# A change to a kernel

A Trainium2 kernel in raw Bass. Each change is traced through the code before it is run; then its result is given, and at the end why.

## The inputs

From the reference program:

~~~python
D_MODEL = 1024
BATCH = 1
SEQ = 256
DEPTH = 2
CHUNK = 64
Q_BLOCK = 128
HEAD_DIM = 64
N_HEADS_TOTAL = D_MODEL // HEAD_DIM
N_HEADS_B = N_HEADS_TOTAL // 4
N_HEADS_A = (N_HEADS_TOTAL - N_HEADS_B) // 2
N_HEADS_C = N_HEADS_TOTAL - N_HEADS_A - N_HEADS_B
DIFF_QK_DIM = HEAD_DIM // 2
DIFF_V_DIM = HEAD_DIM
WIDTH_A = N_HEADS_A * HEAD_DIM
WIDTH_B = N_HEADS_B * DIFF_V_DIM
WIDTH_C = N_HEADS_C * HEAD_DIM
B_QK_WIDTH = N_HEADS_B * 2 * DIFF_QK_DIM
D_MIX = WIDTH_A + WIDTH_B + WIDTH_C
IN_COLS = 3 * WIDTH_A + 2 * B_QK_WIDTH + WIDTH_B + 3 * WIDTH_C
LEFT_CHUNKS = 8
BAND = (LEFT_CHUNKS + 1) * CHUNK
REL_CLIP = 128
D_FF = 2816
NORM_EPS = 1e-6
NEG_INF = -1e30
FFN_RESIDUAL_WEIGHT = 0.5
MEM_LEN = 256
NSA_HEADS = 8
NSA_GROUPS = 2
NSA_HEAD_DIM = 64
CMP_BLOCK = 32
CMP_STRIDE = 16
CMP_HIDDEN = 4 * NSA_HEAD_DIM
SEL_BLOCK = 64
N_SEL = 16
WINDOW = 512
NSA_QBLOCK = 64
FORCE_SCORE = 1e4
GLA_HEADS = 4
GLA_HEAD_DK = 64
GLA_HEAD_DV = 128
GLA_RANK = 16
GLA_TAU = 16.0
def setup_inputs(seed=0):
    out = dict(first_inputs(seed))
    for name, value in second_inputs(seed + 1).items():
        if name != "x":
            out[name + "_2"] = value
    return out
def setup_inputs(seed=0):
    import zlib
    import numpy as np
    out = dict(_drawn_inputs(seed))
    spreads = {}
    factors = {'diff_lambda_q1': 3.687,
     'diff_lambda_k1': 8.0,
     'mem_2': 2.956,
     'ln_mix_2': 8.0,
     'b_merge_2': 8.0,
     'nsa_q_norm_2': 8.0,
     'nsa_k_norm_2': 8.0,
     'cmp_pe_2': 30.772,
     'gla_b_gate_2': 8.0,
     'gla_norm_2': 8.0,
     'mem_norm_2': 8.0,
     'mem_w_kv_2': 2.824,
     'mem_q_norm_2': 8.0,
     'mem_k_norm_2': 8.0,
     'ln_mlp_2': 5.934}
    for name, (base, spread) in spreads.items():
        noise = np.random.default_rng([zlib.crc32(name.encode()), seed]).standard_normal(out[name].shape)
        drawn = base * np.exp(spread * noise) if base else spread * noise
        out[name] = jnp.asarray(drawn.astype(out[name].dtype))
    for name, factor in factors.items():
        out[name] = (out[name] * factor).astype(out[name].dtype)
    return out
~~~

## The kernel

This version passes the check below. Parts that the changes do not touch are left out, as marked.

~~~python
import math
from collections import Counter
from contextlib import ExitStack
from dataclasses import dataclass
from typing import Any
import numpy as np
import concourse.bass as bass
from concourse import mybir
F32 = mybir.dt.float32
F32R = mybir.dt.float32r
I32 = mybir.dt.int32
ALU = mybir.AluOpType
ACT = mybir.ActivationFunctionType
AX = mybir.AxisListType
P = 128
S = 256
# ... lines 17 to 39 left out
LEVELS = (128, 64, 32, 16, 8, 4, 2, 1)
SCORE, TURNED, OUT = (4, 5), 6, 7
# ... lines 42 to 47 left out
def mix1_order():
    order, work = [], []
# ... lines 50 to 84 left out
def mix2_work():
    windows, prep, mem, memory_in, gla, nsa = (
# ... lines 87 to 113 left out
def mix2_order():
    order, merges, work = [], 0, mix2_work()
# ... lines 116 to 164 left out
SEMAPHORES = (
# ... lines 166 to 172 left out
    "qkt", "qk", "score", "mn", "exp", "prob", "pturn", "pt", "o", "rowtile",
    "lsub", "logw", "w",
    "lamp", "lame", "ob_read", "ob_sq", "ob", "obt", "y1hi", "y1lo",
    "z_nk", "z_mk", "z_mv", "z_nq", "z_mq", "z_gr", "z_z3", "z_gqk", "z_gv", "z_cmp", "z_merge",
# ... lines 177 to 180 left out
    "glt", "glow", "gate", "gabs", "gsig", "gsum", "diff", "decay", "eb", "gread", "att", "go", "og",
# ... lines 182 to 185 left out
def memory(nc, T, stack):
# ... lines 187 to 191 left out
    return Memory(
# ... lines 193 to 199 left out
        big=sb("big", [P, 12904]),
# ... lines 201 to 204 left out
        consts=sb("consts", [P, 1024]),
        special=sb("special", [P, 5888]),
        extra=sb("extra", [P, 2048]),
        small=sb("small", [P, 512]),
        psum=stack.enter_context(nc.psum_tensor("psum", [P, 8, 512], F32)),
    )
class Views:
    def __init__(self, M):
        big, special, extra, consts, small = M.big, M.special, M.extra, M.consts, M.small
        at = [0]
# ... lines 215 to 218 left out
        self.ident = consts[:, 0:128]
        self.tri = consts[:, 128:256]
        self.ones = consts[:, 256:384]
        self.ones2 = consts[:, 256:512]
        self.strict = consts[:, 512:640]
        self.causal = consts[:, 640:896]
        self.cmp_table = consts[:, 896:928].rearrange("p (m n) -> p m n", m=MT)
# ... lines 226 to 231 stand in the diff
        self.work_post = tiles(big[:, 4096:6144])
        self.x_cells = (cell(2), cell(2), cell(2))
        self.scale = self.x_cells[2]
        self.f_cells = (cell(2), cell(2), cell(2), cell(2))
        self.eps = cell(1)
# ... lines 237 to 241 left out
        self.trig_flat = extra[:, 1872:1920]
        self.trig = self.trig_flat.rearrange("p (f m i) -> p f m i", f=2, m=3)
        self.hid = [extra[:, 512 + 128 * i:640 + 128 * i] for i in range(3)]
        self.stat = [[cell(8) for _ in range(3)] for _ in range(2)]
        self.z1 = tiles(big[:, 0:6144])
        self.post = [big[:, 6144 + 1024 * i:7168 + 1024 * i] for i in range(3)]
        self.band = big[:, 9216:10752].rearrange("p (h k) -> p h k", h=NA)
# ... lines 249 to 261 left out
        self.masks = self.masks_flat.rearrange("p (i q) -> p i q", i=8)
# ... lines 263 to 271 left out
        self.znq = tiles(big[:, 0:2048])
        self.zz = tiles(big[:, 2048:2640])
        self.gqk = tiles(big[:, 2640:3664])
        self.gv = tiles(big[:, 3664:4688])
        self.gr = tiles(big[:, 4688:5712])
        self.mq = tiles(big[:, 5712:6736])
        self.merge = tiles(big[:, 6736:12880])
        self.windows = [big[:, 6736 + 512 * kv:7248 + 512 * kv] for kv in range(2)]
# ... lines 280 to 299 stand in the diff
        self.pc = extra[:, 1312:1568]
        self.pct = extra[:, 1568:1824]
        self.gates = extra[:, 1824:1872].rearrange("p (m c) -> p m c", m=MT)
        self.glow = self.pct[0:16, :]
        self.kcn = extra[0:32, 1920:1984]
        self.tmp32 = extra[0:32, 1984:2048]
# ... lines 306 to 312 left out
        self.dests = {"nk": self.znq[:, :, 512:1024], "nq": self.znq[:, :, 0:512], "mq": self.mq, "z3": self.zz,
                      "gqk": self.gqk, "gv": self.gv, "mk": M.memkv[:, :, 0:512], "mv": M.memkv[:, :, 512:1024]}
    def qk_jobs(self, kind, M):
# ... lines 316 to 326 left out
        if kind == "gla":
            return [(self.gqk, P * i, self.gla_q[i], 0.125) for i in range(2)] + [
                (self.gqk, 256 + P * i, self.gla_k[i], 1.0) for i in range(2)]
        return [(self.znq, 512, M.kT[:, 0, :], 1.0), (self.znq, 640, M.kT[:, 1, :], 1.0)] + [
            (self.znq, P * j, M.qT[:, j, :], -0.125) for j in range(4)]
def sp_program(M, V, sem, landed):
# ... lines 333 to 337 left out
        slot, slot_hi = c % RING, c % RING_HI
# ... lines 339 to 369 left out
    for layer in range(L):
# ... lines 371 to 379 left out
    for layer in range(L):
        while n["piece"] < L * PIECES1 + layer * PIECES2 + 8:
            piece()
        for kv in range(2):
            if kv:
                sp.wait_ge(sem["z_nk"], layer + 1)
            for i, target in enumerate(V.w1[kv]):
                piece()
                sp.dma_start(target, T["w1"][layer, kv, i]).then_inc(sem[f"w1_{kv}"], 16)
# ... lines 389 to 395 left out
    block, at = divmod(c, PIECES1) if c < L * PIECES1 else divmod(c - L * PIECES1, PIECES2)
# ... lines 397 to 402 left out
        slot, slot_hi = c % RING, c % RING_HI
# ... lines 404 to 409 left out
def pe_program(M, V, sem):
    pe, psum, hi, lo = M.nc.tensor, M.psum, M.hi, M.lo
    h_hi, h_lo, y_hi, y_lo, soft, qT, kT = M.h_hi, M.h_lo, M.y_hi, M.y_lo, M.soft, M.qT, M.kT
    n = Counter()
    free = {0: None, 1: None, "turned": None, "out": None}
    def nxt(name, k=1):
        n[name] += k
        return n[name]
    def wait_free(bank):
        if free[bank]:
            pe.wait_ge(sem[free[bank][0]], free[bank][1])
# ... lines 421 to 424 left out
    def strip_piece(c, j, a_hi, a_lo, bank, feats=None):
        pe.wait_ge(sem["lo"], c + 1)
        slot, slot_hi = c % RING, c % RING_HI
# ... lines 428 to 437 left out
        slot, slot_hi = c % RING, c % RING_HI
# ... lines 439 to 443 left out
    def rows(c, kt, a_hi, a_lo, bank, start, stop=False):
# ... lines 445 to 456 left out
    def last_rows(c, kts, a_hi, a_lo, bank, turn, ylo={}):
# ... lines 458 to 490 left out
        slot, slot_hi = c % RING, c % RING_HI
# ... lines 492 to 503 left out
    def feed_forward(c, strips, gated, n0, turn_next):
        kts = 2 if gated else 4
        def project(c, s):
            second = s == n0 + 1
            if not second:
                pe.wait_ge(sem["prod"], s - (s == n0 + 2))
            for j in range(4):
                strip_piece(c + j, j, h_hi, h_lo, 2 if second else 0)
        def turn(s):
            bank = 4 if s == n0 else 2
            pe.wait_ge(sem["prod"], s + 1)
# ... lines 515 to 520 left out
            t.then_inc(sem["turned"], 1)
# ... lines 522 to 539 left out
        order = [(strips - s) % 2 * kts + i for s in ((2, 1) if gated else (1,)) for i in range(kts)]
# ... lines 541 to 550 left out
    def turn_blocks(slot, cols, last_value):
        pe.wait_ge(sem["prob"], nxt("prob"))
        wait_free("turned")
# ... lines 554 to 567 left out
        bank = SCORE[slot]
        pe.matmul(psum[:, bank, 0:P], q[:, 0:P], k[:, 0:P], start=True, stop=True)
        pe.matmul(psum[:, bank, P:P + S], q[:, P:S], k, start=True, stop=True).then_inc(sem["score"], 1)
        free[slot] = ("mn", nxt("mn", 2))
    def mix1(layer, c0, turn_next):
        turned_qk = {}
        def diff_score(u):
# ... lines 575 to 578 left out
            for j in range(2):
                r = slice(32 * (2 * (h % 2) + j), 32 * (2 * (h % 2) + j) + 32)
                if j:
                    pe.wait_ge(sem["rowtile"], nxt("rowtile"))
                t = pe.matmul(psum[:, SCORE[slot], j * S:j * S + keys], qT[r, h // 2, m * P:m * P + P],
                              kT[r, h // 2, 0:keys], start=True, stop=True)
                t.then_inc(sem["score" if j else "rowtile"], 1)
            free[slot] = ("mn", nxt("mn", 2))
        def diff_out(u):
# ... lines 588 to 592 left out
            for i in range(m + 1):
                t = pe.matmul(psum[:, OUT, (4 * m + h) * 64:(4 * m + h) * 64 + 64], soft[:, slot, 1, i * P:i * P + P],
                              V.z1[:, i, QKV_B + 512 + 64 * h:QKV_B + 576 + 64 * h], start=i == 0, stop=i == m,
                              skip_group_check=True)
            t.then_inc(sem["o"], 1)
        def stick_score(u):
            half, slot = slice(64 * (u % 2), 64 * (u % 2) + 64), u % 2
# ... lines 600 to 606 left out
        def stick_turn(u):
            a = soft[:, u % 2, 0, 0:384]
            pe.wait_ge(sem["prob"], nxt("prob"))
            wait_free("turned")
            pe.matmul(psum[:, TURNED, 0:384], V.tri, a, start=True, stop=False, skip_group_check=True)
            pe.matmul(psum[:, TURNED, P:S], V.ones, a[:, S:384], start=False, stop=True,
                      skip_group_check=True).then_inc(sem["pturn"], 1)
# ... lines 614 to 622 left out
        for step in mix1_order():
# ... lines 624 to 635 left out
            elif what == "unit":
                kind, t = step[1:]
                units = 8 if kind == "diff" else 6
                if t < units:
# ... lines 640 to 643 left out
                    else:
                        half = slice(64 * (t % 2), 64 * (t % 2) + 64)
# ... lines 646 to 660 left out
            elif what == "diff_norm" and step[1] == 2:
                pe.wait_ge(sem["ob"], layer + 1)
                wait_free("turned")
                for i in range(2):
                    for m in range(MT):
                        t = pe.transpose(psum[:, TURNED, i * S + m * P:i * S + m * P + P],
                                         V.ob[:, m * S + i * P:m * S + i * P + P], V.ident)
                t.then_inc(sem["obt"], 1)
                free["turned"] = ("y1lo", nxt("y1lo"))
# ... lines 670 to 676 left out
            elif what == "half":
# ... lines 678 to 684 left out
    def mix2(layer, c0, turn_next):
# ... lines 686 to 698 left out
        def mem_score(u):
# ... lines 700 to 702 left out
            for m in range(MT):
                for k in range(2):
                    t = pe.matmul(psum[:, SCORE[slot], m * S + k * P:m * S + k * P + P], qT[:, u, m * P:m * P + P],
                                  kT[:, u, k * P:k * P + P], start=True, stop=True)
            t.then_inc(sem["score"], 1)
            free[slot] = ("mn", nxt("mn", 2))
        def mem_out(u):
# ... lines 710 to 712 left out
                pe.wait_ge(sem["z_mv"], layer + 1)
            wait_free("out")
            for k in range(2):
                t = pe.matmul(psum[:, OUT, 0:S], M.memkv[:, k, 512 + P * u:640 + P * u],
                              soft[:, slot, 1, k * S:k * S + S], start=k == 0, stop=k == 1)
# ... lines 718 to 754 stand in the diff
            if i == 0:
                pe.wait_ge(sem["z_gqk"], layer + 1)
                turn_qk("gla")
                ready_qk["gla"] = n["qk"]
                pe.wait_ge(sem["z_z3"], layer + 1)
                wait_free("turned")
                for m in range(MT):
                    t = pe.transpose(psum[0:16, TURNED, m * P:m * P + P], V.zz[:, m, 280:296], V.ident)
                t.then_inc(sem["glt"], 1)
                free["turned"] = ("glow", layer + 1)
            elif i == 1:
                pe.wait_ge(sem["glow"], layer + 1)
                wait_free(0)
                for k in range(2):
                    t = pe.matmul(psum[:, SCORE[0], k * S:k * S + S], V.w_gate[:, k * P:k * P + P], V.glow, start=True,
                                  stop=True, skip_group_check=True)
                t.then_inc(sem["gate"], 1)
                free[0] = ("gabs", layer + 1)
            elif i >= 6:
# ... lines 774 to 778 left out
                for k in range(2):
                    for m in range(MT):
                        col = (2 * pair + k) * P
                        t = pe.transpose(psum[:, SCORE[pair], k * S + m * P:k * S + m * P + P],
                                         V.gqk[:, m, col:col + P], V.ident)
                t.then_inc(sem["gt"], 1)
                free[pair] = ("y2lo", nxt("y2lo"))
        def nsa_step(i):
            h4 = V.hid[0].rearrange("p (k e n) -> p k e n", k=2, e=2)
            if i == 0:
# ... lines 789 to 796 stand in the diff
                pe.wait_ge(sem["cdve"], 8 * layer + 3)
                wait_free("turned")
                for e in range(2):
                    t = pe.matmul(psum[0:32, TURNED, 0:64], h4[:, 0, e, :], V.w2[:, 0, e, :], start=e == 0,
                                  stop=e == 1)
                t.then_inc(sem["cpe"], 1)
                free["turned"] = ("cdve", 8 * layer + 4)
            elif i == 4:
                pe.wait_ge(sem["cdve"], 8 * layer + 6)
                wait_free("turned")
                wait_free(0)
                pe.transpose(psum[:, TURNED, 64:96], V.kb, V.ident[0:32, 0:32])
                for e in range(2):
                    t = pe.matmul(psum[:, SCORE[0], 0:64], V.hid_rep[:, e, :], V.w2[:, 1, e, :], start=e == 0,
                                  stop=e == 1)
                t.then_inc(sem["cpe"], 1)
                free["turned"] = free[0] = ("cdve", 8 * layer + 7)
# ... lines 814 to 817 left out
        def nsa_score(u):
            if u == 0:
# ... lines 820 to 822 left out
                for m in range(MT):
                    for j in range(4):
                        t = pe.matmul(psum[:, SCORE[0], m * P + 32 * j:m * P + 32 * j + 32],
                                      qT[:, j, m * P:m * P + P], V.kbd, start=True, stop=True, skip_group_check=True)
                t.then_inc(sem["score"], 1)
                free[0] = ("cmin", layer + 1)
                return
            j, b, g = (u - 1) // 4, (u - 1) // 2 % 2, (u - 1) % 2
            half = slice(64 * g, 64 * g + 64)
            causal_score(u % 2, qT[half, j, :], kT[half, b, :], ready_qk["nsa"])
        def nsa_turn(u):
            if u == 0:
                pe.wait_ge(sem["cprob"], layer + 1)
                wait_free("turned")
                for m in range(MT):
                    t = pe.transpose(psum[:, TURNED, m * P:m * P + P], V.pc[:, m * P:m * P + P], V.ident)
                t.then_inc(sem["cturn"], 1)
                free["turned"] = ("cpt", layer + 1)
                return
            turn_blocks(u % 2, BLOCKS, ("pt", n["pt"] + 1 + (u > 1)))
        def nsa_out(u):
# ... lines 844 to 848 left out
            if b == 0 and g == 0:
                pe.wait_ge(sem["cpt"], layer + 1)
                pe.matmul(psum[:, OUT, col:col + S], V.vb[:, j * P:j * P + P], V.pct, start=True, stop=False,
                          skip_group_check=True)
            pe.wait_ge(sem["pt"], nxt("pt"))
            causal_out(u % 2, 64 * g, V.zz[:, :, b * P + 64 * g:b * P + 64 * g + 64], col, False, True)
            if b == 1 and g == 1:
                free["out"] = ("y2lo", nxt("y2lo"))
        for step in mix2_order():
# ... lines 858 to 873 left out
            elif what == "cmp":
                kv, j = step[1:]
                if j == 0:
                    pe.wait_ge(sem["wsum"], 2 * layer + kv + 1)
                    pe.wait_ge(sem[f"w1_{kv}"], 64 * layer + 64)
                if kv == 0 and j == 0:
# ... lines 880 to 887 stand in the diff
                free["out"] = ("z_cmp", layer + 1)
            elif what == "windows":
                kv = step[1]
                pe.wait_ge(sem["doubled"], layer + 1)
                pe.wait_ge(sem["xlo"], 8 * n["feats"])
                wait_free(kv)
                for g in range(2):
                    for m in range(MT):
                        col = ((m * 2 + kv) * 2 + g) * 128
                        t = pe.transpose(psum[:, SCORE[kv], g * S + m * P:g * S + m * P + P],
                                         V.doubled[:, col:col + 128], V.ident)
                t.then_inc(sem["wt"], 1)
                free[kv] = ("wsum", nxt("wsum"))
# ... lines 901 to 915 left out
                    mem_out(t - 2)
            elif what == "gla":
                gla_step(step[1])
            elif what == "decay" and step[2] == 3:
# ... lines 920 to 927 stand in the diff
                nsa_step(step[1])
            elif what == "nsa_unit":
                t = step[1]
                if t < NSA_UNITS:
# ... lines 932 to 936 left out
            elif what == "rows":
# ... lines 938 to 943 left out
                if b == 1 and i == 0:
                    for bank in (0, 1, "turned", "out"):
# ... lines 946 to 967 left out
    for layer in range(L):
# ... lines 969 to 974 left out
    for layer in range(L):
# ... lines 976 to 980 left out
def act_program(M, V, sem, landed):
    act, psum, T = M.nc.scalar, M.psum, M.T
# ... lines 983 to 985 left out
    def nxt(name, k=1):
        n[name] += k
        return n[name]
    def own(instruction):
        instruction.then_inc(sem["act"], 1)
        act.wait_ge(sem["act"], nxt("act"))
# ... lines 992 to 999 left out
        slot, slot_hi = c % RING, c % RING_HI
# ... lines 1001 to 1010 left out
    def feature_tile(gain, out_hi, banks, m):
        toks = slice(m * P, m * P + P)
        for pair, bank in enumerate(banks):
# ... lines 1014 to 1045 left out
        own(act.activation(t, ss, ACT.Ln, scale=1.0 / D, bias=V.eps))
# ... lines 1047 to 1063 left out
    def feed_forward(c, strips, gated, n0, rstd, once=None):
# ... lines 1065 to 1067 left out
        def project(c, s):
# ... lines 1069 to 1074 left out
            if s:
                act.wait_ge(sem["prod"], s)
# ... lines 1077 to 1080 left out
        def turn(c, s):
            bank = 4 if s == n0 else 2
            out = y_hi[:, (s - n0) % 2 * kts:(s - n0) % 2 * kts + kts, :]
            act.wait_ge(sem["turned"], s + 1)
# ... lines 1085 to 1107 left out
    def turn_qk(kind):
        for i, (_, _, target, scale) in enumerate(V.qk_jobs(kind, M)):
            act.wait_ge(sem["qkt"], nxt("qkt"))
            act.activation(target, psum[:, SCORE[i % 2], 0:S], ACT.Copy, scale=scale).then_inc(sem["qk"], 1)
# ... lines 1112 to 1127 left out
    def mix1(layer, c0, rstd):
# ... lines 1129 to 1137 left out
        for step in mix1_order():
# ... lines 1139 to 1151 left out
            elif what == "unit":
# ... lines 1153 to 1165 left out
                if 0 <= t - 2 < units:
                    o, u = nxt("o"), t - 2
                    if kind != "diff" and u % 2:
                        kt = (0 if kind == "band" else 5) + u // 2
                        col = S * (u // 2 % 2)
                        high_part(y_hi[:, kt, :], psum[:, OUT, col:col + S], ("o", o), "y1hi")
# ... lines 1172 to 1177 left out
            elif what == "diff_norm" and step[1] == 2:
                high_part(flat(y_hi[:, 3:5, :]), psum[:, TURNED, :], ("obt", layer + 1), "y1hi")
            elif what == "rows":
                round_piece(c0 + 24 + step[1] + AHEAD)
            elif what == "half" and step[1:] == (0, 0):
                round_piece(c0 + 24 + KD - 4 + AHEAD)
            elif what == "half" and step[1:] == (0, 3):
                rest = last_rows(c0 + 24 + KD - 4, 4, 0, True)
        return c0 + 24 + KD, rest
    def mix2(layer, c0, rstd):
# ... lines 1188 to 1213 left out
        def gla_step(i):
            if i == 0:
                turn_qk("gla")
            elif i == 2:
                zt, ab = V.gla_z, V.gla_sum
                act.wait_ge(sem["gabs"], layer + 1)
                own(act.activation(ab, zt, ACT.Abs))
# ... lines 1221 to 1227 stand in the diff
                                       accum_out=V.cells8[0][:, k:k + 1])
                t.then_inc(sem["ss"], 1)
            elif i == 5:
                rsqrt(V.cells8)
            elif i >= 6:
                pair = i - 6
                kts = slice(4 + 2 * pair, 6 + 2 * pair)
                high_part(flat(y_hi[:, kts, :]), psum[:, SCORE[pair], :], ("gt", nxt("gt")), "y2hi", V.gla_gain)
        for step in mix2_order():
# ... lines 1237 to 1239 left out
            elif what == "memory_in":
                m = step[1]
                if m == MT:
                    m_rstd = rsqrt(V.m_cells)
                    continue
# ... lines 1245 to 1249 left out
            elif what == "take":
                i = step[1]
                name = names[i]
                if name in ("mk", "nq", "mq", "gqk"):
                    act.wait_ge(sem["used"], piece["strip", i, 3] + 1)
                    act.wait_ge(sem["rstd"], m_rstd if name == "mk" else rstd)
# ... lines 1256 to 1262 stand in the diff
                    t.then_inc(sem["z_gr"], 1)
                    exp_and_ln()
            elif what == "prep" and step[1] == 0:
                act.wait_ge(sem["z_nq"], layer + 1)
                act.wait_ge(sem["z_nk"], layer + 1)
# ... lines 1268 to 1274 left out
            elif what == "mem_unit":
# ... lines 1276 to 1278 left out
                if 0 <= t - 2 < 4:
                    high_part(y_hi[:, Y2_TILE[2] + t - 2, :], psum[:, OUT, 0:S], ("o", nxt("o")), "y2hi")
            elif what == "gla":
                gla_step(step[1])
            elif what == "decay":
                hp, i = step[1:]
                if i in (1, 2):
                    e = V.decays[i - 1]
# ... lines 1287 to 1302 left out
            elif what == "nsa_unit":
# ... lines 1304 to 1310 left out
                if 1 <= u < NSA_UNITS:
                    o, j = nxt("o"), (u - 1) // 4
                    if u % 4 == 0:
                        col = S * (j % 2)
                        high_part(y_hi[:, Y2_TILE[0] + j, :], psum[:, OUT, col:col + S], ("o", o), "y2hi")
# ... lines 1316 to 1353 left out
    for layer in range(L):
# ... lines 1355 to 1369 left out
    for layer in range(L):
# ... lines 1371 to 1380 left out
def dve_program(M, V, sem):
    dve, psum, x = M.nc.vector, M.psum, M.x
# ... lines 1383 to 1386 left out
    def nxt(name, k=1):
        n[name] += k
        return n[name]
# ... lines 1390 to 1392 left out
    def own(instruction):
        instruction.then_inc(sem["dve"], 1)
        dve.wait_ge(sem["dve"], nxt("dve"))
# ... lines 1396 to 1403 left out
    def variance(cells, width):
        ss = cells[0]
        dve.tensor_scalar(ss, ss, 1.0 / width, EPS, ALU.mult, ALU.add).then_inc(sem["var"], 1)
# ... lines 1407 to 1409 left out
    def feature_tile(gain, out_hi, out_lo, banks, m):
        toks = slice(m * P, m * P + P)
        for pair, bank in enumerate(banks):
# ... lines 1413 to 1438 left out
    def row_add(bank, m):
# ... lines 1440 to 1443 left out
        for half in range(2):
            w = slice(512 * half, 512 * half + 512)
            dve.scalar_tensor_tensor(x[:, m, w], psum[:, bank + 2 * m + half, :], y, x[:, m, w], ALU.mult,
                                     ALU.add).then_inc(sem["x"], 1)
# ... lines 1448 to 1454 left out
    def add_plain(bank, m, done):
        dve.wait_ge(sem[done[0]], done[1])
        for half in range(2):
            w = slice(512 * half, 512 * half + 512)
            dve.tensor_tensor(x[:, m, w], x[:, m, w], psum[:, bank + 2 * m + half, :], ALU.add).then_inc(sem["x"], 1)
    def feed_forward(c, strips, gated, n0, rstd, gain, once=None):
# ... lines 1461 to 1464 left out
        def product(s):
            bank = 2 if s == n0 + 1 else 0
            dve.wait_ge(sem["silu"], s + 1)
            if s:
                dve.wait_ge(sem["turned"], s)
# ... lines 1470 to 1474 left out
            t.then_inc(sem["prod"], 1)
# ... lines 1476 to 1515 left out
    def take_turned(slot, width):
# ... lines 1517 to 1519 left out
        dve.tensor_copy(soft[:, slot, 1, 0:width], psum[:, TURNED, 0:width]).then_inc(sem["pt"], 1)
# ... lines 1521 to 1524 left out
    def mix1(layer, c0, rstd):
# ... lines 1526 to 1538 left out
        def finish(kind, u):
# ... lines 1540 to 1542 left out
            elif kind == "diff":
# ... lines 1544 to 1553 left out
                dve.scalar_tensor_tensor(prob[:, 0:keys], prob[:, S:S + keys], V.c_ratio[slot][:, 0:1],
                                         prob[:, 0:keys], ALU.mult, ALU.add).then_inc(sem["prob"], 1)
# ... lines 1556 to 1564 left out
        def turn(kind, u):
# ... lines 1566 to 1572 left out
            dve.tensor_tensor(soft[:, slot, 1, 0:384], V.lb[slot], psum[:, TURNED, 0:384],
                              ALU.add).then_inc(sem["logw"], 1)
# ... lines 1575 to 1585 left out
        def diff_norm(i):
            if i == 0:
                dve.wait_ge(sem["o"], n["o"])
                dve.tensor_tensor(o3, psum[:, OUT, :].rearrange("p (g d) -> p g d", d=64),
                                  V.r0.unsqueeze(2).broadcast_to((P, 8, 64)), ALU.mult).then_inc(sem["ob_read"], 1)
# ... lines 1591 to 1637 left out
    def mix2(layer, c0, rstd):
# ... lines 1639 to 1644 left out
        def windows(i):
            kv = i
# ... lines 1647 to 1691 left out
        def mem_unit(t):
# ... lines 1693 to 1704 left out
            if 0 <= t - 2 < 4:
# ... lines 1706 to 1708 left out
                low_part(y_lo[:, kt, :], psum[:, OUT, 0:S], y_hi[:, kt, :], "y2hi", "y2lo")
            if t < 4:
                normalise(t % 2, ((0, S), (S, S)), None)
        def gla_step(i):
            f3, r3 = (a.rearrange("p m (h d) -> p (m h) d", h=4) for a in (V.gqk, V.gr))
            zt, ab = V.gla_z, V.gla_sum
            if i == 0:
                dve.wait_ge(sem["masks"], 16)
                dve.wait_ge(sem["glt"], layer + 1)
                dve.tensor_copy(V.glow, psum[0:16, TURNED, 0:S]).then_inc(sem["glow"], 1)
            elif i == 1:
                dve.wait_ge(sem["gate"], layer + 1)
                for k in range(2):
                    t = dve.tensor_scalar(zt[:, k, :], psum[:, SCORE[0], k * S:k * S + S], V.b_gate[:, k:k + 1], None,
                                          ALU.add)
                t.then_inc(sem["gabs"], 1)
            elif i == 2:
                dve.wait_ge(sem["gsig"], layer + 1)
                own(dve.scalar_tensor_tensor(zt, zt, 0.0, ab, ALU.min, ALU.subtract))
                for k in range(2):
                    t = dve.tensor_tensor_scan(ab[:, k, :], V.ones2, zt[:, k, :], 0.0, ALU.mult, ALU.add)
# ... lines 1730 to 1735 left out
            elif i == 5:
                dve.wait_ge(sem["rstd"], rsqrt(V.cells8))
                dve.tensor_tensor(f3, r3, V.cells8[2].unsqueeze(2).broadcast_to((P, 8, P)),
                                  ALU.mult).then_inc(sem["gscaled"], 1)
            elif i >= 6:
                pair = i - 6
                kts = slice(4 + 2 * pair, 6 + 2 * pair)
                dve.wait_ge(sem["y2hi"], nxt("y2hi"))
                dve.scalar_tensor_tensor(flat(y_lo[:, kts, :]), psum[:, SCORE[pair], :], V.gla_gain,
                                         f32(flat(y_hi[:, kts, :])), ALU.mult, ALU.subtract).then_inc(sem["y2lo"], 1)
        def decay(hp, i):
            csum = V.gla_sum
            if i < 2:
                if i == 0:
                    dve.wait_ge(sem["o" if hp == 0 else "go"], n["o" if hp == 0 else "go"])
                for k in range(4):
                    half = LEVELS[4 * i + k]
                    b3 = csum[:, hp, :].rearrange("p (n t) -> p n t", t=2 * half)
                    ref = b3[:, :, half - 1:half].broadcast_to((P, S // (2 * half), 2 * half))
                    t = dve.tensor_tensor(V.decays[i][:, k, :].rearrange("p (n t) -> p n t", t=2 * half), b3, ref,
# ... lines 1756 to 1758 left out
            part = i - 2
            qb, kb = (a.unsqueeze(1).broadcast_to((P, 4, S)) for a in (V.gla_q[hp], V.gla_k[hp]))
            e = V.decays[part]
            dve.wait_ge(sem["decay"], nxt("decay"))
            dve.wait_ge(sem["qk"], n["qk"])
# ... lines 1764 to 1787 stand in the diff
            def chain(instruction):
                instruction.then_inc(sem["cdve"], 1)
                dve.wait_ge(sem["cdve"], nxt("cdve"))
            if i == 0:
                dve.wait_ge(sem["cpe"], 3 * layer + 1)
                chain(dve.tensor_copy(h_, psum[:, TURNED, 0:128]))
                own(dve.tensor_tensor(a_, h_, h_, ALU.mult))
                own(dve.tensor_scalar(a_, a_, 0.044715, 1.0, ALU.mult, ALU.add))
                own(dve.tensor_tensor(a_, a_, h_, ALU.mult))
                chain(dve.tensor_scalar(a_, a_, -50.0, None, ALU.max))
            elif i == 1:
                dve.wait_ge(sem["cact"], layer + 1)
                own(dve.tensor_scalar(a_, a_, 1.0, None, ALU.add))
                own(dve.reciprocal(b_, a_))
                chain(dve.tensor_tensor(h_, h_, b_, ALU.mult))
            elif i == 2:
                c1 = V.c_cells[0][0:32, :]
                dve.wait_ge(sem["cpe"], 3 * layer + 2)
                chain(dve.tensor_copy(V.kcn, psum[0:32, TURNED, 0:64]))
                own(dve.tensor_tensor_reduce(V.tmp32, V.kcn, V.kcn, 1.0, 0.0, ALU.mult, ALU.add, c1))
                variance([a[0:32, :] for a in V.c_cells], 64)
            elif i == 3:
# ... lines 1810 to 1814 left out
                chain(dve.tensor_tensor(V.kb.rearrange("p (g d) -> p g d", g=2),
                                        V.kcn.unsqueeze(1).broadcast_to((32, 2, 64)),
                                        V.own_keys.unsqueeze(2).broadcast_to((32, 2, 64)), ALU.mult))
                chain(dve.tensor_copy(V.hid_rep.rearrange("p e (j n) -> p e j n", j=4),
                                      h4[:, 1].unsqueeze(2).broadcast_to((P, 2, 4, 32))))
            elif i == 4:
                dve.wait_ge(sem["cpe"], 3 * layer + 3)
                dve.tensor_copy(V.kbd, psum[:, TURNED, 64:96])
                chain(dve.tensor_copy(V.tmp_v, psum[:, SCORE[0], 0:64]))
                chain(dve.tensor_tensor(V.vb.rearrange("p (h d) -> p h d", h=8),
                                        V.tmp_v.unsqueeze(1).broadcast_to((P, 8, 64)),
                                        V.own_values.unsqueeze(2).broadcast_to((P, 8, 64)), ALU.mult))
                dve.wait_ge(sem["z_z3"], layer + 1)
                dve.tensor_scalar(V.gates, V.zz[:, :, 256:280], -80.0, None, ALU.max).then_inc(sem["gclip"], 1)
            elif i == 5:
                dve.wait_ge(sem["gexp"], layer + 1)
                own(dve.tensor_scalar(V.gates, V.gates, 1.0, None, ALU.add))
                own(dve.reciprocal(V.gates, V.gates))
        def cmp_probs():
            g3 = lambda a, m: a[:, m * P:m * P + P].rearrange("p (h n) -> p h n", n=16)
            tab = lambda a, m: a[:, m, :].unsqueeze(1).broadcast_to((P, 8, 16))
            pc, mn16, sum16, inv16 = V.pc, V.mn16, V.sum16, V.inv16
            all3 = pc.rearrange("p (h n) -> p h n", n=16)
            wide = lambda a: a.unsqueeze(2).broadcast_to((P, 16, 16))
            dve.wait_ge(sem["score"], nxt("score"))
            for m in range(MT):
                t = dve.tensor_tensor(g3(pc, m), g3(psum[:, SCORE[0], :], m), tab(V.cmp_table, m), ALU.add)
# ... lines 1842 to 1861 left out
        def nsa_unit(t):
# ... lines 1863 to 1866 left out
            if t == 1:
                dve.wait_ge(sem["cturn"], layer + 1)
                dve.tensor_copy(V.pct, psum[:, TURNED, 0:S]).then_inc(sem["cpt"], 1)
# ... lines 1870 to 1872 left out
            if 1 <= u < NSA_UNITS:
                pt_used[u % 2] = ("o", nxt("o"))
                if u % 4 == 0:
# ... lines 1876 to 1878 left out
                    low_part(y_lo[:, kt, :], psum[:, OUT, col:col + S], y_hi[:, kt, :], "y2hi", "y2lo")
# ... lines 1880 to 1885 left out
        def branch(b, m):
# ... lines 1887 to 1894 left out
            if b == 0:
                dve.tensor_tensor(V.merged[:, m, :], V.merged[:, m, :], g, ALU.add).then_inc(sem["branch"], 1)
                return
            for half in range(2):
                w = slice(512 * half, 512 * half + 512)
                dve.tensor_tensor(V.merged[:, m, w], V.merged[:, m, w], g[:, w], ALU.add).then_inc(sem["merged"], 1)
        for step in mix2_order():
# ... lines 1902 to 1908 left out
            elif what == "take":
                i = step[1]
                name = names[i]
                if name in ("nk", "mv", "z3", "gv"):
                    dve.wait_ge(sem["used"], piece["strip", i, 3] + 1)
                    dve.wait_ge(sem["rstd"], m_rstd if name == "mv" else rstd)
                    if name == "nk":
                        d6 = V.doubled.rearrange("p (m k g r d) -> p m k g r d", m=MT, k=2, g=2, r=2)
                        for m in range(MT):
                            src = psum[:, 2 * (i % 2) + m, 256:512].rearrange("p (k g d) -> p k g d", k=2, g=2)
                            for k in range(2):
                                t = dve.tensor_scalar(d6[:, m, k], src[:, k].unsqueeze(2).broadcast_to((P, 2, 2, 64)),
                                                      V.scale[:, m:m + 1], None, ALU.mult)
                        t.then_inc(sem["doubled"], 1)
                    cols = slice(0, 256 if name == "nk" else V.dests[name].shape[2])
                    take(V.dests[name][:, :, cols], 2 * (i % 2), V.m_cells[2] if name == "mv" else V.scale, "z_" + name)
                elif name == "merge":
                    cols = slice(512 * merges, 512 * merges + 512)
                    merges += 1
                    dve.wait_ge(sem["used"], piece["strip", i, 3] + 1)
                    for m in range(MT):
                        t = dve.scalar_tensor_tensor(V.merge[:, m, cols], psum[:, 2 * (i % 2) + m, :],
                                                     V.scale[:, m:m + 1], V.b_merge[:, cols], ALU.mult, ALU.add)
# ... lines 1932 to 1938 stand in the diff
                prep(step[1])
            elif what == "mem":
                mem_step(step[1])
                n["qk"] += 4 * (step[1] in (4, 8))
# ... lines 1943 to 1970 left out
    def rotations(s):
# ... lines 1972 to 1986 left out
        elif s == 3:
            for part in (6.28125, c_mid, rest - c_mid):
                own(dve.scalar_tensor_tensor(angf, turns, -part, angf, ALU.mult, ALU.add))
            own(dve.tensor_scalar(angf[:, 0:24], angf[:, 0:24], math.pi / 2, None, ALU.add))
        elif s in (4, 5):
            own(dve.tensor_scalar(turns, angf, math.pi, -2 * math.pi, ALU.is_gt, ALU.mult))
            own(dve.tensor_tensor(angf, angf, turns, ALU.add))
# ... lines 1994 to 2024 left out
    for layer in range(L):
# ... lines 2026 to 2033 left out
    for layer in range(L):
# ... lines 2035 to 2041 left out
def build(nc, T):
    with ExitStack() as stack:
        M = memory(nc, T, stack)
        V = Views(M)
        sem = {name: stack.enter_context(nc.semaphore("s_" + name)) for name in SEMAPHORES}
# ... lines 2047 to 2054 left out
    per = PIECE // cols
# ... lines 2056 to 2065 left out
    both = np.concatenate([gate.reshape(D, FFN_STRIPS, 256), up.reshape(D, FFN_STRIPS, 256)], 2).reshape(D, -1)
    return ffn_pieces(pieces_of(both, 512), pieces_of(down, 1024), FFN_STRIPS, 2)
def stream_of(a):
# ... lines 2069 to 2078 left out
    for l in range(L):
        q, kc, vc, ks, vs, kw, vw, g, gq, gk, gv, gr, gl, mq, mg = np.split(a["w_in_2"][l], np.cumsum(sizes)[:-1], 1)
# ... lines 2081 to 2084 left out
        gqk = np.concatenate([gq, gk], 1)
        mk, mv = np.split(a["mem_w_kv_2"][l], 2, 1)
        strips = {"nk": np.concatenate([ks, kw, kc, vc], 1), "nq": q, "z3": low, "mk": mk, "mq": mq, "mv": mv, "gqk": gqk,
                  "gv": gv, "gr": gr}
# ... lines 2089 to 2101 left out
def shape_constants():
    p, q = np.arange(P)[:, None], np.arange(P)[None, :]
    keys = np.arange(S)[None, :]
# ... lines 2105 to 2109 left out
    c[:, 640:896] = np.where(keys <= P + p, 0, BIG)
    for m in range(MT):
        n = np.arange(16)[None, :]
        seen = (16 * n + 31 <= m * P + p) & (n < N_CMP)
        c[:, 896 + 16 * m:912 + 16 * m] = np.where(seen, 0, BIG)
# ... lines 2115 to 2120 stand in the diff
    slopes = np.exp2(-8.0 * np.arange(1, NB + 1, dtype=np.float32) / NB)
    alibi = np.concatenate([np.float32(s) * dist + late for s in slopes], 1).astype(np.float32)
    masks = np.zeros((P, 8, P), np.float32)
    for i, half in enumerate(LEVELS[1:]):
        masks[:, i] = (p // (2 * half) == q // (2 * half)) & (p % (2 * half) < half) & (q % (2 * half) >= half)
    masks[:, 7] = p == q
    lam = [0.8 - 0.6 * math.exp(-0.3 * l) for l in range(L)]
    lam = np.array([[v, 1.0 - v] for v in lam], np.float32)
    return c, alibi, masks.reshape(P, 1024), lam
def by_tile(g):
    return np.ascontiguousarray(np.swapaxes(g.reshape(g.shape[:-1] + (-1, P)), -1, -2))
def kernel(**inputs):
# ... lines 2133 to 2135 left out
    consts, alibi, masks, lam = shape_constants()
    rel = np.clip(P - np.arange(-127, 256), -128, 128) + 128
    band = a["rel_bias"][:, :, rel]
    at = np.arange(S)[None, :] - np.arange(P)[:, None] + 127
    arrays = {
        "stream": stream_of(a), "x": a["x"], "mem": a["mem_2"], "positions": a["positions_2"].astype(np.int32),
        "consts": consts, "special1": alibi, "masks": masks, "lam_const": lam,
# ... lines 2143 to 2148 left out
        "w1": np.stack([np.stack([pieces_of(w, 256) for w in a["cmp_w1_2"][l]]) for l in range(L)]),
# ... lines 2150 to 2168 left out
~~~

## The check

Each version is built for the chip and then run in the instruction-level simulator with its race detector on. The run must end, and the outputs must be finite and agree with the reference within bounds. A version can fail by a data race, a semaphore race, a deadlock, NaN or inf, wrong values, a read of memory that it has not written, or a refusal by the build. The simulator fills memory that was never written with NaN and refuses most reads of bytes that still belong to an earlier tile.

## Change 1, to the kernel above

~~~diff
--- before.py
+++ after.py
@@ -226,6 +226,7 @@
         self.cmp_valid = consts[:, 928:960].rearrange("p (m n) -> p m n", m=MT)
         self.own_values = consts[:, 960:968]
         self.own_keys = consts[0:32, 968:970]
+        self.quarters = consts[:, 984:1016]
         self.work_act = tiles(big[:, 0:1024])
         self.work_prod = tiles(big[:, 1024:2048])
         self.work_sq = tiles(big[:, 2048:4096])
@@ -280,20 +281,21 @@
         self.w1 = [[a[:, at:at + 1024] for a, at in places] for places in (
             ((big, 4688), (extra, 0), (big, 7760), (big, 8784)), ((big, 2640), (big, 3664), (big, 10832), (big, 11856)))]
         self.doubled = big[:, 9808:10832]
-        self.gla_q = [big[:, 1408 + 256 * i:1664 + 256 * i] for i in range(2)]
+        self.gla_q = [big[:, 1536 + 256 * i:1792 + 256 * i] for i in range(2)]
         self.gla_k = [M.kT[:, 2 + i, :] for i in range(2)]
         self.gla_z, self.gla_sum = (
             a.rearrange("p (a t) -> p a t", a=2) for a in (big[:, 5712:6224], extra[:, 512:1024]))
         self.decays = [big[:, at:at + 1024].rearrange("p (l t) -> p l t", l=4) for at in (4688, 5712)]
-        self.gla_prod = big[:, 0:1024]
-        self.att = [big[:, 1024 + 128 * i:1152 + 128 * i] for i in range(2)]
-        self.att_off = big[:, 1280:1408]
+        self.gla_prod = big[:, 0:1280]
+        self.att_flat, self.att_off_flat = big[:, 1280:1536], extra[:, 1024:1280]
+        self.att, self.att_off = [[a[:, 128 * i:128 * i + 128] for i in range(2)]
+                                  for a in (self.att_flat, self.att_off_flat)]
         self.merged = self.merge[:, :, 2 * D:3 * D]
         self.q_buf = M.memkv[:, :, :].rearrange("p m c -> p (m c)").rearrange("p (l t) -> p l t", l=8)
         self.softf = M.soft[:, :, :, :].rearrange("p a b c -> p (a b c)")
         self.mem_sq, self.head_sq = [flat(M.qT), flat(M.kT)], tiles(self.softf[:, 1024:2048])
         self.vb = extra[:, 0:512]
-        self.hid_rows = extra[0:32, 0:512]
+        self.hid_rows = extra[:, 0:512]
         self.hid_rep = extra[:, 896:1152].rearrange("p (e c) -> p e c", e=2)
         self.kb = extra[0:32, 1152:1280]
         self.kbd = extra[:, 1280:1312]
@@ -718,37 +720,44 @@
             t.then_inc(sem["o"], 1)
             free["out"] = ("y2lo", nxt("y2lo"))
         def gla_score(hp, u):
-            hh, m = u // 2, u % 2
-            half, toks = slice(64 * hh, 64 * hh + 64), slice(m * P, m * P + P)
+            m, part = u // 2, u % 2
+            toks = slice(m * P, m * P + P)
             pe.wait_ge(sem["eb"], n["eb"])
             wait_free(0)
             wait_free(1)
-            for i in range(8):
-                l = i + 1
-                if i < 7:
+            order = [(hh, i) for i in range(4) for hh in range(2)]
+            if u == 2:
+                wait_free("turned")
+                order = [(0, None)] + order[:5] + [(1, None)] + order[5:]
+            for hh, i in order:
+                half = slice(64 * hh, 64 * hh + 64)
+                if i is None:
+                    pe.matmul(psum[:, TURNED, hh * P:hh * P + P], V.decays[0][half, 0, 0:P], V.q_buf[half, 0, P:S],
+                              start=True, stop=True, skip_group_check=True)
+                    continue
+                l = 4 * part + i + 1
+                if l < 8:
                     lhsT, rhs = V.decays[l // 4][half, l % 4, toks], V.q_buf[half, l, toks]
                 else:
                     lhsT, rhs = V.gla_k[hp][half, toks], V.gla_q[hp][half, toks]
-                t = pe.matmul(psum[:, SCORE[i // 4], (i % 4) * P:(i % 4) * P + P], lhsT, rhs, start=True, stop=True,
+                t = pe.matmul(psum[:, SCORE[hh], i * P:i * P + P], lhsT, rhs, start=True, stop=True,
                               skip_group_check=True)
-            if m:
-                wait_free("turned")
-                t = pe.matmul(psum[:, TURNED, 0:P], V.decays[0][half, 0, 0:P], V.q_buf[half, 0, P:S], start=True,
-                              stop=True)
             t.then_inc(sem["score"], 1)
             free[0] = free[1] = ("gread", nxt("gread"))
-            if m:
-                free["turned"] = ("att", n["gread"])
-        def gla_out(hp, u):
-            h, m, slot = 2 * hp + u // 2, u % 2, u % 2
+            if u == 2:
+                free["turned"] = ("gread", n["gread"])
+        def gla_out(hp, m):
             pe.wait_ge(sem["att"], nxt("att"))
-            if u == 0 and hp == 0:
+            if m == 0 and hp == 0:
                 pe.wait_ge(sem["z_gv"], layer + 1)
             wait_free("turned")
-            o = psum[:, TURNED, 384:512]
-            t = pe.matmul(o, V.att[slot], V.gv[:, m, h * P:h * P + P], start=True, stop=not m)
-            if m:
-                t = pe.matmul(o, V.att_off, V.gv[:, 0, h * P:h * P + P], start=False, stop=True)
+            for hh in range(2):
+                h = 2 * hp + hh
+                o = psum[:, TURNED, S + hh * P:S + hh * P + P]
+                t = pe.matmul(o, V.att[hh], V.gv[:, m, h * P:h * P + P], start=True, stop=not m, skip_group_check=True)
+                if m:
+                    t = pe.matmul(o, V.att_off[hh], V.gv[:, 0, h * P:h * P + P], start=False, stop=True,
+                                  skip_group_check=True)
             t.then_inc(sem["go"], 1)
             free["turned"] = ("og", nxt("og"))
         def gla_step(i):
@@ -789,8 +798,8 @@
                 pe.wait_ge(sem["z_cmp"], layer + 1)
                 wait_free("turned")
                 for k in range(4):
-                    t = pe.transpose(psum[:, TURNED, 32 * k:32 * k + 32], V.hid_rows[:, k * P:k * P + P],
-                                     V.ident[0:32, 0:32])
+                    t = pe.matmul(psum[:, TURNED, 32 * k:32 * k + 32], V.hid_rows[:, k * P:k * P + P], V.quarters,
+                                  start=True, stop=True)
                 t.then_inc(sem["cpe"], 1)
                 free["turned"] = ("cdve", 8 * layer + 1)
             elif i == 2:
@@ -880,8 +889,9 @@
                     wait_free("out")
                 for jj in range(4):
                     k = 4 * j + jj
-                    t = pe.matmul(psum[0:32, OUT, kv * 256:kv * 256 + 256], V.windows[kv][:, 32 * k:32 * k + 32],
-                                  V.w1[kv][j][:, jj * 256:jj * 256 + 256], start=k == 0, stop=k == 15)
+                    t = pe.matmul(psum[32 * jj:32 * jj + 32, OUT, kv * 256:kv * 256 + 256],
+                                  V.windows[kv][:, 32 * k:32 * k + 32],
+                                  V.w1[kv][j][:, jj * 256:jj * 256 + 256], start=j == 0, stop=j == 3)
                 if kv and j == 3:
                     t.then_inc(sem["hidden"], 1)
             elif what == "take_cmp":
@@ -920,8 +930,8 @@
                 n["eb"] += 2
             elif what == "gla_unit":
                 hp, t = step[1:]
-                if 0 <= t - 1 < 4:
-                    gla_out(hp, t - 1)
+                if t in (2, 4):
+                    gla_out(hp, t // 2 - 1)
                 if t < 4:
                     gla_score(hp, t)
             elif what == "nsa":
@@ -1221,7 +1231,7 @@
                 own(act.activation(ab, ab, ACT.Exp, scale=-1.0))
                 act.activation(ab, ab, ACT.Ln, bias=1.0).then_inc(sem["gsig"], 1)
             elif i == 3:
-                act.wait_ge(sem["og"], 8 * layer + 8)
+                act.wait_ge(sem["og"], 4 * layer + 4)
                 f3 = V.gqk.rearrange("p m (h d) -> p (m h) d", h=4)
                 for k in range(8):
                     t = act.activation(V.gla_prod[:, P * k:P * k + P], f3[:, k, :], ACT.Square,
@@ -1256,7 +1266,7 @@
                     take(V.dests[name], 2 * (i % 2), V.m_cells[2] if name == "mk" else V.scale, "z_" + name)
                 elif name == "gr":
                     act.wait_ge(sem["used"], piece["strip", i, 3] + 1)
-                    act.wait_ge(sem["att"], 8 * (layer + 1))
+                    act.wait_ge(sem["att"], 4 * (layer + 1))
                     for m in range(MT):
                         t = act.activation(V.gr[:, m, :], psum[:, 2 * (i % 2) + m, :], ACT.Silu,
                                            scale=V.scale[:, m:m + 1])
@@ -1764,24 +1774,26 @@
             dve.tensor_tensor(V.q_buf[:, 4 * part:4 * part + 4], e, qb, ALU.mult)
             dve.tensor_tensor(e, e, kb, ALU.mult).then_inc(sem["eb"], 1)
         def gla_unit(hp, t):
-            if 0 <= t - 1 < 4:
-                u = t - 1
-                h, m = 2 * hp + u // 2, u % 2
-                og = V.gqk.rearrange("p m (h d) -> p m h d", h=4)
+            if t in (2, 4):
+                m = t // 2 - 1
                 dve.wait_ge(sem["go"], nxt("go"))
-                dve.tensor_copy(og[:, m, h, :], psum[:, TURNED, 384:512]).then_inc(sem["og"], 1)
+                dve.tensor_copy(V.gqk[:, m, S * hp:S * hp + S], psum[:, TURNED, S:2 * S]).then_inc(sem["og"], 1)
             if t < 4:
-                m, slot = t % 2, t % 2
-                prod = V.gla_prod
+                part = t % 2
+                prod = V.gla_prod.rearrange("p (h i q) -> p h i q", h=2, i=5)
+                masks = V.masks[:, 4 * part:4 * part + 4, :].unsqueeze(1).broadcast_to((P, 2, 4, P))
                 dve.wait_ge(sem["score"], nxt("score"))
-                dve.tensor_tensor(prod.rearrange("p (i q) -> p i q", i=8),
-                                  psum[:, 4:6, :].rearrange("p a (i q) -> p (a i) q", i=4), V.masks,
+                if t == 2:
+                    dve.tensor_copy(V.att_off_flat, psum[:, TURNED, 0:S])
+                dve.tensor_tensor(prod[:, :, 0:4, :], psum[:, 4:6, :].rearrange("p h (i q) -> p h i q", i=4), masks,
                                   ALU.mult).then_inc(sem["gread"], 1)
                 dve.wait_ge(sem["gread"], nxt("gread"))
-                r = dve.tensor_reduce(V.att[slot], prod.rearrange("p (i q) -> p q i", i=8), AX.X, ALU.add)
-                if m:
-                    r = dve.tensor_copy(V.att_off, psum[:, TURNED, 0:P])
-                r.then_inc(sem["att"], 1)
+                by_query = prod.rearrange("p h i q -> p h q i")
+                if part:
+                    dve.tensor_reduce(V.att_flat.rearrange("p (h q) -> p h q", h=2), by_query, AX.X,
+                                      ALU.add).then_inc(sem["att"], 1)
+                else:
+                    own(dve.tensor_reduce(prod[:, :, 4, :], by_query[:, :, :, 0:4], AX.X, ALU.add))
         def nsa_step(i):
             h_, a_, b_ = V.hid
             h4 = V.hid[0].rearrange("p (k e n) -> p k e n", k=2, e=2)
@@ -1932,7 +1944,7 @@
                     t.then_inc(sem["z_merge"], 1)
             elif what == "take_cmp":
                 dve.wait_ge(sem["hidden"], layer + 1)
-                dve.tensor_copy(V.hid_rows, psum[0:32, OUT, :]).then_inc(sem["z_cmp"], 1)
+                dve.tensor_copy(V.hid_rows, psum[:, OUT, :]).then_inc(sem["z_cmp"], 1)
             elif what == "windows":
                 windows(step[1])
             elif what == "prep":
@@ -2115,6 +2127,7 @@
         c[:, 928 + 16 * m:944 + 16 * m] = seen
     c[:, 960:968] = p // 16 == np.arange(8)[None, :]
     c[:32, 968:970] = p[:32] // 16 == np.arange(2)[None, :]
+    c[:, 984:1016] = p % 32 == np.arange(32)[None, :]
     c[:, 976:984] = np.power(np.float32(500000.0), -np.arange(8, dtype=np.float32) / 8)
     dist = np.abs(P + p - keys).astype(np.float32)
     late = np.where((keys // 64) > (P + p) // 64, BIG, 0).astype(np.float32)
~~~

### Trace

1. Hunks in order.
- Views: `quarters` = consts 984:1016. `gla_q` moves to big 1536:2048. `gla_prod` grows to big 0:1280, `att_flat` is big 1280:1536, `att_off_flat` is extra 1024:1280. `hid_rows` takes all 128 partitions of extra 0:512.
- PE `gla_score`/`gla_out`: a unit becomes (token tile m, level part) for both heads. Banks 4 and 5 hold head 0 and head 1, and bank 6 holds the off-diagonal blocks (0:256) and outputs (256:512).
- PE compression: four column tiles in bank 7, then a matmul with `quarters` in place of a transpose.
- PE steps: `gla_out` at t = 2 and 4.
- ACT: waits become `og` 4·layer+4 and `att` 4·(layer+1).
- DVE `gla_unit`: new copies, mask product, two-stage reduction. `take_cmp` copies 128 partitions.
- Host: fills the `quarters` columns.

2. Space inside big. Products end at 1280, `att_flat` at 1536, and `gla_q[1]` at 1536+512 = 2048, where `zz` starts. `znq` is the 0:2048 underneath. The new reach is 1920:2048, which is `znq` m=1, cols 896:1024 (nk data). Does the ACT write of `gla_q` beat the last read of nk? The old `gla_q[0]` already covered 1536:1664, in the same m=1 nk block, and the job list turns both 512 and 640 blocks of nk together. Their `qkt`/`qk` handshakes precede the gla jobs if the nsa turn precedes them. The old layout needed the same order for 1408:1920, which held m=1 q and nk blocks from both groups.

3. Does `quarters` collide in consts? Named columns are 960:968, 968:970 and 976:984; 984:1016 is free among these and below 1024. Value is `p % 32 == n`, so row p feeds column p mod 32.

4. Compression by hand. For k = 4j+jj the output is partitions 32jj:32jj+32, columns kv*256. Chain jj runs j = 0,1,2,3 with start at j=0 and stop at j=3. On trn2 `first_mm` clears a bank times the quadrants written, so the four starts of one kv clear separate quadrants. The kv=1 start clears bits of finished kv=0 sums, not data. M = 32 at start partitions 0, 32, 64, 96 is a legal column tile, and different column tiles may share a bank. `hidden` rides only on the kv=1, j=3, jj=3 matmul; the Trainium skill's TensorE page says matmuls complete in program order, so that covers the other three.

5. `take_cmp` copies [128, 512], all of bank 7, every quadrant now written. The matmul gives [128, 32] = sum over p of `hid_rows[p,c]`·`quarters[p,n]`, the sum of the four partial quadrants, which equals the old 16-term sum. All operands are fp32, K = 128. The new rows of extra 0:512 last held `w1[0][1]`, read before `hidden`. Views of that range in the left-out lines cannot be checked.

6. Level mapping. Part 0: l = 1..4, masks 0..3. Part 1: l = 5, 6, 7 and l = 8 (the plain k·q pair), masks 4..7, mask 7 being the diagonal. l=4 reads `decays[1]` index 0. Every old (l, mask) pair appears once. PSUM writes go to `SCORE[hh]`, i*P, and DVE reads `"p h (i q) -> p h i q"`, matching.

7. Reduction. The part 0 product fills slots 0..3 of each head (stride 640), then `own(tensor_reduce)` puts their sum in slot 4. Part 1 rewrites slots 0..3 and reduces all five. Is slot 4 read before it lands? `own` waits on the `dve` semaphore, and the part 1 product is followed by a `gread` wait. Patterns are h, q, i: three free dims, output two. Input slots 0..3 and output slot 4 are disjoint.

8. Counts, hp=0 from zero. t=0: score 1, gread 1. t=1: score 2, gread 2, att 1. t=2: PE waits att 1, go 1; DVE waits go 1, og 1; PE `gla_score(2)` waits og 1 for bank 6, then score 3; DVE gread 3. t=3: gread 4, att 2. t=4: PE waits att 2, go 2, og 2. hp=1 ends at att 4, og 4, go 4, which agrees with both ACT constants. No cycle: at t=2 DVE serves `go` before waiting for score 3.

9. Reuse of `att_flat`. The t=3 reduction follows the DVE wait for go 1, so PE has finished reading m=0. The hp=1, t=1 write follows go 2. `att_off_flat` is written at t=2, read by PE after att 2, and rewritten after go 2. Its copy carries no increment, but it precedes the product that raises `gread` and the reduction that raises `att` on VectorE's strict FIFO. Bank 6 is therefore released after the copy.

10. Does extra 1024:1280 collide with `hid_rep` (896:1152) and `kb` (1152:1280)? Both are written in DVE `nsa_step(3)`. If that step stood between `gla_unit(1,2)` and PE's last `gla_out`, the off block would be destroyed. `mix2_order` is left out. `hid` at 512:896 shares bytes with `gla_sum`, but that alone does not put the steps after t=4. No printed line shows a clash.

11. Row tiles. Head 0 uses partitions 0:64, head 1 uses 64:128; these are different row tiles and may run together. In the score banks each bank gets one tile only. In bank 6 at u=2 both tiles write: `(0, None)`, then (0,0),(1,0),(0,1),(1,1),(0,2), then `(1, None)`, with no semaphore. `diff_score` uses a `rowtile` wait for adjacent writes of this kind. Can the two overlap? Starts and ends are in program order. `(1, None)` cannot start before (0,2), and (0,2) uses the same array rows as (0,0) and (0,1), which stream after `(0, None)`. Two whole streams of 128 columns lie between, so the writes are apart in time. A detector that demands a semaphore rather than separation would object; the Trainium skill's PSUM page leaves that synchronisation to software. This stays open.

12. `gla_out` in bank 6: K = 128 each. For m=1, head 0 starts and accumulates before head 1's start clears the bits, so no partial sum is lost. The og copy writes `V.gqk[:, m, S*hp:S*hp+S]`, heads 2hp and 2hp+1, from 256:512. The transposes of `gqk` were already taken in gla step 0.

13. Weighing. Arithmetic, counts and buffer reuse close. Two points remain: the unsemaphored row-tile pair in bank 6, whose riskiest write `(1, None)` is kept apart by `order[:5]`, and the unseen placement of `nsa_step(3)` against `att_off_flat`. Neither is shown to fail. The forecast is a pass, with a bank conflict as the leading alternative.

Verdict before the run: it passes the check (chance of passing: 66 in 100).

### Result

The version failed with a data race.

~~~text
PsumBankConflict: PSUM bank conflict (core 0): PE WRITE(psum) and the earlier PE WRITE(psum) both use PSUM bank 6, partitions 0-31, and nothing orders them: the earlier instruction is PE instruction #5278 and engine PE is only synchronized with PE instructions through #5277. PSUM collision: two Tensor Engine matmuls from different row tiles (stationary operands at SBUF partitions 0 and 64, tiling mode 64x128) write the same PSUM bank quadrant (partitions 0-127 and 0-127) without ordering. The PE array runs different row tiles of one tiling mode concurrently; on trn2 this is NRT error 1004 (PSUM_COLLISION) at 4 or more fp32 columns per matmul and silently wrong sums at 1-2 columns.
Prior Instruction I-9504 :  PE Matmult wait:S[s_og]>=1 out=[dt.float32@psum_set+3072:[[4096, 128], [1, 128]]] in=[dt.float32@memkv_set+128:[[2048, 64], [1, 128]], dt.float32@big_set+4688:[[12904, 64], [1, 128]]] start_tensor_calc=True stop_tensor_calc=True tile_size=(64, 128) tile_position=(0, 0) 
Current Instruction I-9510 :  PE Matmult out=[dt.float32@psum_set+3200:[[4096, 128], [1, 128]]] in=[dt.float32@memkv_set+131200:[[2048, 64], [1, 128]], dt.float32@big_set+830544:[[12904, 64], [1, 128]]] start_tensor_calc=True stop_tensor_calc=True tile_size=(64, 128) tile_position=(64, 0) 
~~~

## Trying a fix

Step 11 located it: I-9504 is `(0, None)` (column 3072, tile row 0), I-9510 is `(1, None)` (column 3200, tile row 64), both in bank 6. `order[:5]` supplies distance but no ordering; the second write needs the `rowtile` wait that `diff_score` uses.

~~~diff
--- before.py
+++ after.py
@@ -733,6 +733,10 @@
                 half = slice(64 * hh, 64 * hh + 64)
                 if i is None:
-                    pe.matmul(psum[:, TURNED, hh * P:hh * P + P], V.decays[0][half, 0, 0:P], V.q_buf[half, 0, P:S],
-                              start=True, stop=True, skip_group_check=True)
+                    if hh:
+                        pe.wait_ge(sem["rowtile"], nxt("rowtile"))
+                    t = pe.matmul(psum[:, TURNED, hh * P:hh * P + P], V.decays[0][half, 0, 0:P],
+                                  V.q_buf[half, 0, P:S], start=True, stop=True, skip_group_check=True)
+                    if not hh:
+                        t.then_inc(sem["rowtile"], 1)
                     continue
                 l = 4 * part + i + 1
~~~

The `(0, None)` matmul raises `rowtile` once and `(1, None)` waits for exactly that count through the shared PE counter, so no deadlock or count drift arises. The score banks keep one row tile each, and `gla_out` waits for `att`. The remaining risk is what the first fault hid: `nsa_step(3)` writing over `att_off_flat`, or a left-out wait on an old `go` or `att` count. Neither is shown, so a pass is more likely. Chance of passing: 83 in 100.

The patched version passed the check.

The run confirms that the `rowtile` increment and wait clear the bank 6 conflict, and no second fault showed; the patched version was not run on a chip. The patch cures the fault and keeps the whole change, giving up only a possible overlap between the first off-diagonal block and what follows the wait. The cause's "column 3072" is an element offset: the blocks start at columns 0 and 128 of bank 6. The forecast's doubt about left-out waits was a guess, and the run reported none. Its claim that no count drift arises also rests on left-out lines, where `rowtile` may be used again; the passing run shows no such drift.

## Why change 1 failed

The deciding rule, in both the message and the Trainium skill's PSUM page, is that different row tiles of one tiling mode may not write one PSUM bank quadrant without ordering between them; the page adds that software must synchronise them. Disjoint columns do not help. Before the change each odd unit wrote one off-diagonal block, and the waits for `att` and then `og` stood between one head's block and the next.

Chip harm is unclear. Three 128-column matmuls on partitions 0:64 stand between the two writes, and the TensorE page has matmuls start and end in program order, so the writes may well be apart in time. This spacing was not run on a chip.

The trace in hindsight. Step 11 found the exact pair and the missing wait, then answered its own question with "so the writes are apart in time", while it left open that a detector could object. The misjudgement is in the weighing, which let distance in the queue count as order. The printed code, cited in step 11 itself, pointed the other way: `diff_score` puts a `rowtile` wait between writes of partition-offset tiles to one bank. Step 13 then called the point "kept apart by `order[:5]`", which is spacing and not a wait.

Step 2 mislabels big 1920:2048 as nk data. The `take` of nk writes only 256 columns (`cols = slice(0, 256 if name == "nk" ...)`), which are `znq` columns 512:768, so columns 896:1024 are not written by it. The slip does not bear on the failure.

Step 9 relies on VectorE's order for the `att_off_flat` copy, which has no increment of its own. The runs do not contradict it: the patched version keeps that copy, and the kernel before the change likewise raised `att` on a copy that followed an unmarked `tensor_reduce`. The patched version also keeps the placement that step 10 doubted. Neither was reported, which settles nothing for a chip.

To carry over. When a change lets matmuls from different row tiles of one tiling mode (here operands at partitions 0 and 64) write one PSUM bank quadrant, look for a semaphore wait or an explicit drain that orders the second write after the first; intervening matmuls and disjoint columns are neither.
